# A change to a kernel

A Trainium2 kernel in raw Bass. Each change is traced through the code before it is run; then its result is given, and at the end why.

## The inputs

From the reference program:

~~~python
D_MODEL = 1024
BATCH = 1
SEQ = 128
DEPTH = 2
DEC_BATCH = 1
DEC_SEQ = 512
PAST_LEN = 128
GRID_W = 64
HEAD_DIM = 64
N_RET_HEADS = 8
N_NA_HEADS = 8
RET_WIDTH = N_RET_HEADS * HEAD_DIM
NA_WIDTH = N_NA_HEADS * HEAD_DIM
MIX_WIDTH = RET_WIDTH + NA_WIDTH
IN_WIDTH = 4 * RET_WIDTH + 3 * NA_WIDTH
D_FF = 2816
CONV_W = 3
CHUNK = 128
NA_KH_MAX = 8
NA_KW = 16
NA_QB = 16
NA_KB = 2 * NA_KW
ATTN_QBLOCK = 128
ROPE_BASE = 10000.0
EPS = 1e-6
NEG_INF = -1e9
kernel_name = "hymba_retention_natten_prefix_dit"
_drawn_inputs = setup_inputs
def setup_inputs(seed: int = 0) -> dict:
    key = jax.random.key(seed)
    ks = jax.random.split(key, 24)
    f32 = jnp.float32
    def nrm(k, shape, scale):
        return scale * jax.random.normal(k, shape, f32)
    decay_base = jnp.log(jnp.power(2.0, 5.0 + jnp.arange(N_RET_HEADS, dtype=f32)) - 1.0)
    return {
        'x_prompt': nrm(ks[0], (BATCH, SEQ, D_MODEL), 1.0),
        'x_sample': nrm(ks[1], (DEC_BATCH, DEC_SEQ, D_MODEL), 1.0),
        'c': nrm(ks[2], (DEC_BATCH, D_MODEL), 1.0),
        'cache_na_k': nrm(ks[3], (DEC_BATCH, DEPTH, PAST_LEN, N_NA_HEADS, HEAD_DIM), 1.0),
        'cache_na_v': nrm(ks[4], (DEC_BATCH, DEPTH, PAST_LEN, N_NA_HEADS, HEAD_DIM), 1.0),
        'state_ret_fwd': nrm(ks[5], (DEC_BATCH, DEPTH, N_RET_HEADS, HEAD_DIM, HEAD_DIM), 0.5),
        'state_ret_bwd': nrm(ks[6], (DEC_BATCH, DEPTH, N_RET_HEADS, HEAD_DIM, HEAD_DIM), 0.5),
        'c_ctx': nrm(ks[7], (D_MODEL,), 1.0),
        'ada_w': nrm(ks[8], (DEPTH, D_MODEL, 6 * D_MODEL), 0.5 * D_MODEL ** -0.5),
        'ada_b': nrm(ks[9], (DEPTH, 6 * D_MODEL), 0.02),
        'g_pre_mix': 1.0 + nrm(ks[10], (DEPTH, D_MODEL), 0.05),
        'g_post_mix': 1.0 + nrm(ks[11], (DEPTH, D_MODEL), 0.05),
        'g_pre_ffn': 1.0 + nrm(ks[12], (DEPTH, D_MODEL), 0.05),
        'g_post_ffn': 1.0 + nrm(ks[13], (DEPTH, D_MODEL), 0.05),
        'w_in': nrm(ks[14], (DEPTH, D_MODEL, IN_WIDTH), D_MODEL ** -0.5),
        'ret_decay_fwd': decay_base + nrm(ks[15], (DEPTH, N_RET_HEADS), 0.1),
        'ret_decay_bwd': decay_base + nrm(ks[16], (DEPTH, N_RET_HEADS), 0.1),
        'na_rpb': nrm(ks[17], (DEPTH, N_NA_HEADS, 2 * NA_KH_MAX - 1, 2 * NA_KW - 1), 0.5),
        'w_out': nrm(ks[18], (DEPTH, MIX_WIDTH, D_MODEL), MIX_WIDTH ** -0.5),
        'w_up': nrm(ks[19], (DEPTH, D_MODEL, 2 * D_FF), D_MODEL ** -0.5),
        'conv_w': nrm(ks[20], (DEPTH, CONV_W, 2 * D_FF), CONV_W ** -0.5),
        'conv_b': nrm(ks[21], (DEPTH, 2 * D_FF), 0.02),
        'w_down': nrm(ks[22], (DEPTH, D_FF, D_MODEL), D_FF ** -0.5),
    }
def setup_inputs(seed=0):
    import zlib
    import numpy as np
    out = dict(_drawn_inputs(seed))
    spreads = {}
    factors = {'state_ret_fwd': 8.0, 'state_ret_bwd': 8.0, 'conv_b': 5.187}
    for name, (base, spread) in spreads.items():
        noise = np.random.default_rng([zlib.crc32(name.encode()), seed]).standard_normal(out[name].shape)
        drawn = base * np.exp(spread * noise) if base else spread * noise
        out[name] = jnp.asarray(drawn.astype(out[name].dtype))
    for name, factor in factors.items():
        out[name] = (out[name] * factor).astype(out[name].dtype)
    return out
~~~

## The kernel

This version passes the check below. Parts that the changes do not touch are left out, as marked.

~~~python
from contextlib import ExitStack
import numpy as np
import concourse.bass as bass
from concourse import mybir
F32 = mybir.dt.float32
F32R = mybir.dt.float32r
F16 = mybir.dt.float16
ACT = mybir.ActivationFunctionType
ALU = mybir.AluOpType
AX = mybir.AxisListType
P = 128
D = 1024
DEPTH = 2
CTX = 128
LAT = 512
TOK = CTX + LAT
NT = TOK // P
TH = TOK // 2
GRID_W = 64
ROWS = LAT // GRID_W
DH = 64
H = 8
HP = H // 2
F = 2816
KD = D // P
KF = F // P
W = 512
NB_IN = 7
W_IN_COL = [0, 1, 2, 3, 6, 4, 5]
EPS = 1e-6
NEG = -1e9
BIG = 3.0e38
SCALE = DH ** -0.5
CB = 16
NQB = GRID_W // CB
DIST = 7 * P
SLOTS = 4
ADA = 6 * KD
ADA_FIRST = 2 * KD
G_IN = NB_IN * 4
G_OUT = 2 * 4
G_UP = 2 * KF
DOWN_KT = [(2 * i, 2 * i + 1) for i in range(10)] + [(20,), (21,)]
G_DOWN = 2 * len(DOWN_KT)
GW = G_IN + G_OUT + G_UP + G_DOWN
BIAS_ROUND = 12
GS = ADA + GW
ROUNDS = GS // SLOTS
# ... lines 49 to 51 left out
LEAD_ROUNDS = ADA_FIRST // SLOTS
# ... lines 53 to 55 left out
S_HALF = (G_DOWN + ADA_FIRST) // 2
assert GS % SLOTS == 0 and GW % SLOTS == 0 and S_HALF % SLOTS == 0 and S_DOWN0 + 2 * S_HALF == GS
assert S_UP0 % SLOTS == 0 and W_UP0 % SLOTS == 0 and ADA_FIRST + 4 * NB_IN + 4 == ADA
def stream_in(b, q):
    return 8 * b + (q if q < 2 else q + 2)
def stream_out(q):
    return S_OUT0 + q + 2 * min(q // 2, 2)
def stream_down(q):
    n, i = divmod(q, len(DOWN_KT))
    return S_DOWN0 + S_HALF * n + (i if i < 4 else 2 * i - 3)
def stream_ada(col):
    if col < ADA_FIRST:
        n, i = divmod(col, ADA_FIRST // 2)
        return S_DOWN0 + S_HALF * n + 4 + 2 * i
    b, q = divmod(col - ADA_FIRST, 4)
    return 8 * b + (q + 2 if q < 2 else q + 4)
C_TAP, C_CB, C_AB, C_GM, C_GF, C_PM, C_PF = 0, 132, 176, 224, 232, 240, 248
NPAR = 256
UNITS = [(jb, h) for jb in range(NQB + 1) for h in range(H)]
NBIAS = 5
def key_blocks(jb):
    if jb == NQB:
        return [], 0
    if jb == 0:
        return [1, 0], 3
    if jb == NQB - 1:
        return [NQB - 1, NQB - 2], 0
    return [jb - 1, jb, jb + 1], 1
def build(nc, t):
    with ExitStack() as ctx:
        def sem(name):
            return ctx.enter_context(nc.semaphore(name))
        def sb(name, shape, dt=F32, stack=ctx):
            return stack.enter_context(nc.sbuf_tensor(name, shape, dt))
        x = sb("x", [P, NT, D])
        raw = sb("raw", [P, SLOTS, 1024])
        w_hi = sb("w_hi", [P, SLOTS, 1024], F32R)
        w_lo = sb("w_lo", [P, SLOTS, 1024], F32R)
# ... lines 94 to 125 left out
            m_hi = sb("m_hi", [P, 4, TOK], F32R, s)
            m_lo = sb("m_lo", [P, 4, TOK], F32R, s)
# ... lines 128 to 173 left out
        bank = [ctx.enter_context(nc.psum_tensor(f"bank{i}", [P, 512], F32)) for i in range(8)]
        CTX_BANK = (4, 7)
        PER, PRIME, LEAD = {}, {}, {}
        def counted(name, per, prime=0, lead=0):
            s_ = sem(name)
            PER[s_], PRIME[s_], LEAD[s_] = per, prime, lead
            return s_
# ... lines 181 to 188 left out
        w_used = counted("w_used", GW, 4)
# ... lines 190 to 235 left out
        NU = len(UNITS)
# ... lines 237 to 247 left out
        y_done = counted("y_done", 4 * (NT - 1))
# ... lines 249 to 261 left out
        mlo_done = counted("mlo_done", 2 * KF)
        primed = sem("primed")
        block = ctx.enter_context(nc.Block())
        def stage(eng, layer):
            reg = eng.alloc_register()
            eng.reg_mov(reg, layer)
            return eng.snap(reg, min_val=0, max_val=DEPTH - 1)
        def at(s_, layer, n):
            return layer * PER[s_] + (n + PRIME[s_] + LEAD[s_])
        def full(s, layer):
            return raw_full[s % SLOTS], at(raw_full[s % SLOTS], layer, 16 * (s // SLOTS + 1))
        def freed(s, layer):
            return raw_free[s % SLOTS], at(raw_free[s % SLOTS], layer, s // SLOTS + 1)
        def stream_of(g):
            if g < W_OUT0:
                return stream_in(g // 4, g % 4)
            if g < W_UP0:
                return stream_out(g - W_OUT0)
            return g - W_UP0 + S_UP0 if g < W_DOWN0 else stream_down(g - W_DOWN0)
        halves = [(DH * (h % 2), h // 2) for h in range(H)]
        def in_bank(b, tt):
            return (NT * b + tt) % 7
        def qk_bank(b, tt):
            return (NT * (b + 2) + tt % 2) % 7
        qk_blocks = [0, 1, 5, 6]
        GB_BANKS = [5, 6, 7, 4]
        MIX_BANKS = [3, 4, 5, 6, 3]
        NA_BANKS = [0, 1, 2, 7]
        RET_BANKS = [5, 6, 7, 2, 3]
        out_bank = [[0, 1, 2, 3, 4], [5, 6, 7, 0, 1]]
        @block.sync
        def _(sp_):
            sp_.dma_start(cond[:].rearrange("p c d -> p (c d)"), t["cond"].to_broadcast([P, 2 * D])).then_inc(cond_in, 16)
            sp_.wait_ge(primed, 1)
            def stream(layer, first, last):
                with sp_.Fori(first, last) as r:
                    rnd = r if layer is None else sp_.snap(layer * ROUNDS + r + LEAD_ROUNDS)
                    for s in range(SLOTS):
                        src = t["stream"][s, bass.ds(rnd, 1), :, :].rearrange("o p n -> p (o n)")
                        sp_.wait_ge(raw_free[s], rnd + 1)
                        sp_.dma_start(raw[:, s, :], src).then_inc(raw_full[s], 16)
            stream(None, 0, 1)
            for dst, src in [(ident[:], t["ident"]), (rope[:], t["rope"]), (dist[:], t["dist"]), (qpos[:], t["qpos"]),
                             (kpos[:], t["kpos"]), (masks[:], t["masks"]),
                             (x[:, 0, :], t["xp"]), (x[:, 1:NT, :], t["xs"].rearrange("(i p) d -> p i d", p=P))]:
                sp_.dma_start(dst, src).then_inc(const_in, 16)
            stream(None, 1, LEAD_ROUNDS)
            with sp_.Fori(0, DEPTH) as layer:
                lay = bass.ds(layer, 1)
                for dst, src in [(par[:], t["par"][lay].rearrange("o p n -> p (o n)")),
                                 (dec[:, 0, :], t["dec_f"][lay].to_broadcast([P, H])),
                                 (dec[:, 1, :], t["dec_b"][lay].to_broadcast([P, H])),
                                 (st0[:], t["st0"][lay].rearrange("o p n -> p (o n)")),
                                 (ctx_kT[:], t["ctx_kT"][lay].rearrange("o p n -> p (o n)")),
                                 (ctx_v[:, :, 0:DH], t["ctx_v"][lay].rearrange("o p h d -> (o p) h d"))]:
                    sp_.dma_start(dst, src).then_inc(par_in, 16)
                stream(layer, 0, BIAS_ROUND)
                sp_.dma_start(bias_raw[:], t["bias"][lay].rearrange("o p n -> p (o n)")).then_inc(bias_in, 16)
                sp_.wait_ge(st_done, at(st_done, layer, 1))
                sp_.dma_start(t["st"][lay].rearrange("o p n -> (o p) n"), stt[:]).then_inc(kv_out, 16)
                sp_.wait_ge(in_copied, at(in_copied, layer, 3 * NT))
                sp_.dma_start(t["nv"][lay].rearrange("o p n -> (o p) n"), vn[:, 0, :]).then_inc(kv_out, 16)
                sp_.dma_start(vt[:, 0, :, 0:DH], vn[:, 0, :].rearrange("p (h d) -> p h d", h=H)).then_inc(v_moved, 16)
                for r in range(ROWS):
                    tt, p0 = 1 + r // 2, GRID_W * (r % 2)
                    for jb in range(NQB):
                        sp_.dma_start(vt[CB * r:CB * (r + 1), 1 + jb, :, 0:DH],
                                      vn[p0 + CB * jb:p0 + CB * (jb + 1), tt, :].rearrange("p (h d) -> p h d", h=H)
                                      ).then_inc(v_moved, 16)
                stream(layer, BIAS_ROUND, BIAS_ROUND + 4)
                sp_.wait_ge(in_copied, at(in_copied, layer, 4 * NT + 1))
                sp_.dma_start(t["nk"][lay].rearrange("o p n -> (o p) n"), tm[:, 0, :]).then_inc(kv_out, 16)
                stream(layer, BIAS_ROUND + 4, ROUNDS)
            for tt in range(NT):
                sp_.wait_ge(x_done, DEPTH * 2 * NT + NT + tt + 1)
                dst = t["yp"] if tt == 0 else t["ys"][(tt - 1) * P:tt * P, :]
                sp_.dma_start(dst, x[:, tt, :]).then_inc(y_out, 16)
            sp_.wait_ge(y_out, 16 * NT)
            sp_.wait_ge(kv_out, 16 * 3 * DEPTH)
        @block.gpsimd
        def _(pool):
            for n, (s_, k) in enumerate((s_, k) for s_, k in PRIME.items() if k):
                pool.memset(prime[:, n:n + 1], 0.0).then_inc(s_, k)
            pool.memset(eps[:], EPS).then_inc(primed, 1)
            with pool.Fori(0, DEPTH) as layer:
                pool.wait_ge(bias_in, at(bias_in, layer, 16))
                for e_, part in enumerate([1, 0, 1, 2, 1]):
                    pool.tensor_tensor(
                        bias[:, :, e_, :].rearrange("p h (r c) -> p h r c", c=CB),
                        bias_raw[:].rearrange("p (h r) k -> p h r k", h=H)[:, :, :, part * CB:(part + 1) * CB],
                        masks[:, e_, :].unsqueeze(1).unsqueeze(1).to_broadcast([P, H, ROWS, CB]),
                        ALU.add).then_inc(bias_done, 1)
        MOD_PRE, MOD_ALL = 2, 5
        LG_ABS, LG_ALL = 2, 19
        def tile_done(b, tt, layer):
            if tt < NT - 1:
                return in_done, at(in_done, layer, (NT - 1) * b + tt + 1)
            return w_used, at(w_used, layer, 4 * b + 4)
        def half_done(w, n, tt, layer):
            if tt < NT - 1:
                return y_done, at(y_done, layer, (NT - 1) * (2 * w + n) + tt + 1)
            last = W_DOWN0 + len(DOWN_KT) * (n + 1) if w else W_OUT0 + 4 * (n + 1)
            return w_used, at(w_used, layer, last)
        def kt_free(q, layer):
            n, kt = divmod(q, KF)
            if n == 0 and kt < 4:
                return at(w_used, layer, W_DOWN0)
            if kt >= 4:
                kt -= 4
            else:
                n, kt = 0, max(k for k in range(KF) if k % 4 == kt)
            gi = next(i for i, kts in enumerate(DOWN_KT) if kt in kts)
            return at(w_used, layer, W_DOWN0 + len(DOWN_KT) * n + gi + 1)
        def x_ready(w, tt, layer):
            return at(x_done, layer, NT * w + tt + 1 - NT)
        def width(g):
            return 512 if g >= W_DOWN0 and (g - W_DOWN0) % len(DOWN_KT) >= 10 else 1024
        def blk(ap):
            return ap.rearrange("p (a q) -> p a q", a=4)
        def grid(ap, jb):
            return ap.rearrange("p (r c) -> p r c", c=GRID_W)[:, :, CB * jb:CB * (jb + 1)]
        def tap(i, c, j):
            return par[:, bass.ds(2 * j + (C_TAP + (i * 2 + c % 2) * KF + c // 2), 1)]
        @block.scalar
        def _(act):
# ... lines 387 to 390 left out
            def split_hi(g, layer):
                s, n = stream_of(g), width(g)
                act.wait_ge(*full(s, layer))
                act.wait_ge(w_used, at(w_used, layer, g - 3))
                act.activation(w_hi[:, g % 4, 0:n], raw[:, s % 4, 0:n], ACT.Copy).then_inc(hi_done, 1)
            def pre_norm(w, layer):
                for tt in range(NT):
# ... lines 398 to 412 left out
            def toe_table(h, layer):
                if h >= 2:
                    act.wait_ge(ret_p, at(ret_p, layer, 5 * (h - 1)))
                act.activation(toe[:, h % 2, :], dist[:], ACT.Copy, scale=lg[:, 0, h:h + 1]).then_inc(toe_lin, 1)
                act.wait_ge(toe_min, at(toe_min, layer, h + 1))
                act.activation(toe[:, h % 2, :], toe[:, h % 2, :], ACT.Exp).then_inc(toe_exp, 1)
            def query_decay(a, layer):
                if a >= 2:
                    act.wait_ge(ret_av, at(ret_av, layer, 10 * (a - 1)))
                act.activation(qf[:, a % 2, 0, :], qpos[:, 0, :], ACT.Exp, scale=lgp[:, 0, a:a + 1])
                act.activation(qf[:, a % 2, 1, :], qpos[:, 1, :], ACT.Exp,
                               scale=lgp[:, 1, a:a + 1]).then_inc(qf_exp, 1)
            def pair_out(a, layer):
                act.wait_ge(ret_av, at(ret_av, layer, 10 * (a + 1)))
                act.activation(oT[:, a, 0:LAT], bank[a % 2][:], ACT.Copy).then_inc(ret_oT, 1)
# ... lines 428 to 444 left out
            def gate_rows(w, layer):
                gb = gb_ffn if w else gb_mix
                for i in range(4):
                    act.wait_ge(gb_mm, at(gb_mm, layer, 4 * w + i + 1))
                    act.activation(gb[:, i // 2, (i % 2) * W:(i % 2 + 1) * W], bank[GB_BANKS[i]][:],
                                   ACT.Copy).then_inc(gb_done, 1)
            def half_squares(w, n, layer):
                for tt in range(NT):
                    b = tt if w else out_bank[n][tt]
                    i = 2 * NT * w + NT * n + tt
                    act.wait_ge(*half_done(w, n, tt, layer))
                    act.activation((sq_ffn if w else sq_mix)[:, 0:W], bank[b][:], ACT.Square,
                                   accum_out=ssq[:, n, tt:tt + 1]).then_inc(y_sq, 1)
                    act.wait_ge(y_sq, at(y_sq, layer, i + 1))
                    if n == 1:
                        act.wait_ge(y_base, at(y_base, layer, w + 1))
                        act.activation(std[:, tt:tt + 1], ssq[:, 1, tt:tt + 1], ACT.Sqrt, bias=base[:, tt:tt + 1],
                                       scale=1.0 / D).then_inc(post_std, 1)
            with act.Fori(0, DEPTH) as the_layer:
# ... lines 464 to 523 left out
                for i in range(NU + 6):
                    if i < NU:
                        jb, h = UNITS[i]
                        n = P * len(key_blocks(jb)[0])
                        act.wait_ge(na_m, at(na_m, layer, i + 1))
                        e_ = act.activation(sp[:, i % 4, 0:P], bank[NA_BANKS[i % 4]][:, 0:P], ACT.Exp,
# ... lines 530 to 534 left out
                    if 2 <= i < NU + 2:
                        u = i - 2
                        n = P * (1 + len(key_blocks(UNITS[u][0])[0]))
                        act.wait_ge(na_t, at(na_t, layer, u + 1))
                        if u >= 2:
# ... lines 540 to 555 left out
                for g in range(W_OUT0 + 4, W_OUT0 + 7):
                    split_hi(g, layer)
                half_squares(0, 0, layer)
                split_hi(W_OUT0 + 7, layer)
                half_squares(0, 1, layer)
                layer = stage(act, the_layer)
                pre_norm(1, layer)
                with act.Fori(0, KF // 2) as j:
                    def gate_silu(c):
                        act.wait_ge(conv_done, at(conv_done, layer, 4 * j + c + 1))
                        act.activation(cv[:, c, :], cv[:, c, :], ACT.Silu).then_inc(silu_done, 1)
                    for c in range(4):
                        act.wait_ge(w_used, at(w_used, layer, 4 * j + W_UP0 + c + 1))
                        act.wait_ge(m_done, at(m_done, layer, 2 * j + c // 2 - 1))
                        bias_ = par[:, bass.ds(2 * j + (C_CB + (c % 2) * KF + c // 2), 1)]
                        act.activation(cv[:, c, 0:TH], bank[c][:, 0:TH], ACT.Identity, bias=bias_, scale=tap(1, c, j))
                        act.activation(cv[:, c, TH:TOK], bank[4 + c][:, 0:TH], ACT.Identity, bias=bias_,
                                       scale=tap(1, c, j)).then_inc(tap_mid, 1)
                        act.wait_ge(raw_full[c], at(raw_full[c], layer, 16 * (j + (S_UP0 // 4 + 2))))
                        act.activation(w_hi[:, c, :], raw[:, c, :], ACT.Copy).then_inc(hi_done, 1)
                        if c == 2:
                            gate_silu(1)
                    gate_silu(3)
                layer = stage(act, the_layer)
                for gi in range(G_DOWN):
                    if 2 <= gi and gi + 2 < G_DOWN:
                        split_hi(W_DOWN0 + gi + 2, layer)
                    n, i = divmod(gi, len(DOWN_KT))
                    for kt in DOWN_KT[i]:
                        q = KF * n + kt
                        act.wait_ge(w_used, kt_free(q, layer))
                        act.wait_ge(m_done, at(m_done, layer, kt + 1))
                        act.activation(m_hi[:, kt % 4, :], m[:, kt, :], ACT.Copy).then_inc(mhi_done, 1)
                    if gi == len(DOWN_KT):
                        half_squares(1, 0, layer)
                half_squares(1, 1, layer)
        @block.vector
        def _(dve):
            def split_lo(g, layer):
                s, n = stream_of(g), width(g)
                dve.wait_ge(hi_done, at(hi_done, layer, g + 1))
                dve.tensor_tensor(w_lo[:, g % 4, 0:n], raw[:, s % 4, 0:n], w_hi[:, g % 4, 0:n].bitcast(F32),
                                  ALU.subtract).then_inc(raw_free[s % 4], 1)
            def ada_products(col, src, slot, start):
                dve.tensor_tensor_reduce(ada_sq[:], src, cond[:, 0, :], 1.0, start, ALU.mult, ALU.add,
                                         mod[:, col, 0:1]).then_inc(ada_part, 1)
                dve.tensor_tensor_reduce(src, src, cond[:, 1, :], 1.0, start, ALU.mult, ALU.add,
                                         mod[:, col, 1:2]).then_inc(raw_free[slot], 1)
            def ada(col, layer):
                s = stream_ada(col)
                dve.wait_ge(*full(s, layer))
                n = col - ADA_FIRST if col >= ADA_FIRST else col + ADA - ADA_FIRST
                dve.wait_ge(ada_part, at(ada_part, layer, n))
                ada_products(col, raw[:, s % 4, :], s % 4, 0.0 if col < ADA_FIRST else par[:, C_AB + col:C_AB + col + 1])
            def times_gain(f0, c0, plus):
                return dve.scalar_tensor_tensor(mod[:, f0:f0 + KD, :], mod[:, f0:f0 + KD, :], plus,
                                                par[:, c0:c0 + KD].unsqueeze(2).to_broadcast([P, KD, 2]),
                                                ALU.add, ALU.mult)
            def pre_norm(w, layer):
                for tt in range(NT):
                    i = NT * w + tt
                    dve.wait_ge(pre_std, at(pre_std, layer, i + 1))
# ... lines 618 to 656 left out
            def decays(layer):
                n = LG_ABS
                lg_in = dec[:].rearrange("p a h -> p (a h)")
                T = [lgt[:, i, :] for i in range(4)]
                def after():
                    dve.wait_ge(lg_step, at(lg_step, layer, n))
# ... lines 663 to 723 left out
            def toe_lower(h, layer):
                dve.wait_ge(toe_lin, at(toe_lin, layer, h + 1))
                dve.scalar_tensor_tensor(toe[:, h % 2, :], dist[:], nlg[:, h:h + 1], toe[:, h % 2, :],
                                         ALU.mult, ALU.min).then_inc(toe_min, 1)
            def toe_diagonal(h, layer):
                dve.wait_ge(toe_exp, at(toe_exp, layer, h + 1))
                dve.tensor_tensor(toe[:, h % 2, 3 * P:4 * P], toe[:, h % 2, 3 * P:4 * P], ident[:],
                                  ALU.add).then_inc(toe_done, 1)
            def decay_queries(a, layer):
                dve.wait_ge(qf_exp, at(qf_exp, layer, a + 1))
                dve.tensor_tensor(qf[:, a % 2, :, :], qf[:, a % 2, :, :],
                                  qT[:, a, P:TOK].unsqueeze(1).to_broadcast([P, 2, LAT]), ALU.mult).then_inc(qf_done, 1)
# ... lines 736 to 789 left out
            def post_norm(w, layer):
                gb, y, z = (gb_ffn, y_ffn, zt_ffn) if w else (gb_mix, y_mix, zt)
                dve.wait_ge(gb_done, at(gb_done, layer, 4 * w + 4))
                for tt in range(NT):
                    c, i = (0 if tt == 0 else 1), NT * w + tt
                    dve.wait_ge(post_std, at(post_std, layer, i + 1))
                    dve.reciprocal(rstd[:, tt:tt + 1], std[:, tt:tt + 1]).then_inc(post_rstd, 1)
                    dve.wait_ge(post_rstd, at(post_rstd, layer, i + 1))
                    if tt:
                        dve.wait_ge(x_done, at(x_done, layer, i))
                    src = bank[tt if w else out_bank[1][tt]][:]
                    dve.scalar_tensor_tensor(z[:, 0:W], y[:, tt, :], rstd[:, tt:tt + 1], gb[:, c, 0:W],
                                             ALU.mult, ALU.mult).then_inc(post_y, 1)
                    dve.scalar_tensor_tensor(z[:, W:D], src, rstd[:, tt:tt + 1], gb[:, c, W:D],
                                             ALU.mult, ALU.mult).then_inc(post_y, 1)
                    dve.wait_ge(post_y, at(post_y, layer, 2 * i + 2))
                    dve.tensor_tensor(x[:, tt, :], x[:, tt, :], z[:], ALU.add).then_inc(x_done, 1)
            def first_half(w, layer):
                y = y_ffn if w else y_mix
                for tt in range(NT):
                    dve.wait_ge(y_sq, at(y_sq, layer, 2 * NT * w + tt + 1))
                    dve.tensor_copy(y[:, tt, :], bank[tt][:]).then_inc(y_copied, 1)
                dve.wait_ge(y_sq, at(y_sq, layer, 2 * NT * w + NT))
                dve.tensor_scalar(base[:], ssq[:, 0, :], 1.0 / D, EPS, ALU.mult, ALU.add).then_inc(y_base, 1)
# ... lines 814 to 822 left out
            with dve.Fori(0, DEPTH) as the_layer:
# ... lines 824 to 854 left out
                for tt in range(NT):
                    dve.wait_ge(mix_hi, at(mix_hi, layer, tt + 1))
                    dst = (slice(None), slice(0, HP), slice(tt * P, (tt + 1) * P))
                    dve.tensor_tensor(aT_lo[dst], blk(bank[MIX_BANKS[tt]][:]), aT_hi[dst].bitcast(F32),
                                      ALU.subtract).then_inc(mix_lo, 1)
# ... lines 860 to 862 left out
                for i in range(NU + 6):
                    if i < NU:
                        jb, h = UNITS[i]
                        keys, e0 = key_blocks(jb)
                        n = P * len(keys)
                        dve.wait_ge(na_s, at(na_s, layer, i + 1))
                        if i >= 4:
# ... lines 870 to 873 left out
                        else:
                            dve.tensor_reduce(cmax[:, i % 4, 0:1], bank[NA_BANKS[i % 4]][:, 0:P], AX.X, ALU.max, negate=True)
                            dve.tensor_tensor_reduce(sp[:, i % 4, P:P + n], bank[NA_BANKS[i % 4]][:, P:P + n],
                                                     bias[:, h, e0:e0 + len(keys), :].rearrange("p e k -> p (e k)"),
                                                     -1.0, BIG, ALU.add, ALU.min, cmax[:, i % 4, 1:2]).then_inc(na_c, 1)
                            dve.wait_ge(na_c, at(na_c, layer, i + 1))
# ... lines 880 to 888 left out
                    if 1 <= i <= NU:
                        u = i - 1
                        n = P * (1 + len(key_blocks(UNITS[u][0])[0]))
                        sum_, r_ = esum[:, u % 4, 0:1], 2 * u
                        dve.wait_ge(na_e, at(na_e, layer, u + 1))
# ... lines 894 to 916 left out
                for g in range(W_OUT0 + 4, W_OUT0 + 7):
                    split_lo(g, layer)
                first_half(0, layer)
                split_lo(W_OUT0 + 7, layer)
                post_norm(0, layer)
                layer = stage(dve, the_layer)
                pre_norm(1, layer)
                with dve.Fori(0, KF // 2) as j:
                    for c in range(4):
                        t_ = cv[:, c, :]
                        dve.wait_ge(tap_mid, at(tap_mid, layer, 4 * j + c + 1))
                        for lo, ps_, n in ((0, bank[c], CTX - 1), (CTX, bank[c], TH - CTX), (TH, bank[4 + c], TH - 1)):
                            dve.scalar_tensor_tensor(t_[:, lo + 1:lo + 1 + n], ps_[:, lo % TH:lo % TH + n], tap(0, c, j),
                                                     t_[:, lo + 1:lo + 1 + n], ALU.mult, ALU.add).then_inc(tap_left, 1)
                        dve.wait_ge(tap_left, at(tap_left, layer, 12 * j + 3 * c + 3))
                        for lo, ps_, n in ((1, bank[c], CTX - 1), (CTX + 1, bank[c], TH - CTX - 1), (TH, bank[4 + c], TH)):
                            i_ = dve.scalar_tensor_tensor(t_[:, lo - 1:lo - 1 + n], ps_[:, lo % TH:lo % TH + n], tap(2, c, j),
                                                          t_[:, lo - 1:lo - 1 + n], ALU.mult, ALU.add)
                        i_.then_inc(conv_done, 1)
                        dve.wait_ge(hi_done, at(hi_done, layer, 4 * j + (W_UP0 + 4 + c + 1)))
                        dve.tensor_tensor(w_lo[:, c, :], raw[:, c, :], w_hi[:, c, :].bitcast(F32),
                                          ALU.subtract).then_inc(raw_free[c], 1)
                        if c >= 2:
                            s = c - 2
                            dve.wait_ge(silu_done, at(silu_done, layer, 2 * j + s + 1))
                            dve.tensor_tensor(m[:, bass.ds(2 * j + s, 1), :], cv[:, 2 * s:2 * s + 1, :],
                                              cv[:, 2 * s + 1:2 * s + 2, :], ALU.mult).then_inc(m_done, 1)
                layer = stage(dve, the_layer)
                for gi in range(G_DOWN):
                    if 2 <= gi and gi + 2 < G_DOWN:
                        n, i = divmod(gi + 2, len(DOWN_KT))
                        if i >= 4:
                            ada(ADA_FIRST // 2 * n + i - 4, layer)
                        split_lo(W_DOWN0 + gi + 2, layer)
                    n, i = divmod(gi, len(DOWN_KT))
                    for kt in DOWN_KT[i]:
                        q = KF * n + kt
                        dve.wait_ge(mhi_done, at(mhi_done, layer, q + 1))
                        dve.tensor_tensor(m_lo[:, kt % 4, :], m[:, kt, :], m_hi[:, kt % 4, :].bitcast(F32),
                                          ALU.subtract).then_inc(mlo_done, 1)
                    if gi == len(DOWN_KT):
                        first_half(1, layer)
                post_norm(1, layer)
        @block.tensor
        def _(pe):
            pe.wait_ge(const_in, 16 * 8)
            def mm3(out, lh, ll, rh, rl, start, stop):
                pe.matmul(out, ll, rh, start=start, stop=False)
                pe.matmul(out, lh, rl, start=False, stop=False)
                return pe.matmul(out, lh, rh, start=False, stop=stop)
            def pre_norm_tp(w, layer):
                for k in range(KD):
                    i = KD * w + k
                    if k == 0:
                        pe.wait_ge(diag_done, at(diag_done, layer, NT * w + NT))
                    if k >= 2:
                        pe.wait_ge(norm_mod, at(norm_mod, layer, i - 1))
                    ks = slice(k * P, (k + 1) * P)
                    pe.matmul(bank[CTX_BANK[k % 2]][:, 0:P], x[:, 0, ks], diag[:, 0, :], start=True, stop=True)
                    for tt in range(1, NT):
                        i_ = pe.matmul(bank[5 + k % 2][:, (tt - 1) * P:tt * P], x[:, tt, ks], diag[:, tt, :],
                                       start=True, stop=True)
                    i_.then_inc(norm_tp, 1)
            def qk_transposes(b, tts, layer):
                if tts[0] == 0:
                    if b < 2:
                        pe.wait_ge(rope_done, at(rope_done, layer, NT * (b + 1)))
                    else:
                        pe.wait_ge(in_copied, at(in_copied, layer, NT * (b - 1)))
# ... lines 986 to 993 left out
            def bank_free(b, tt, layer):
# ... lines 995 to 1013 left out
                if b == 1 and tt < 2:
                    pe.wait_ge(norm_mod, at(norm_mod, layer, KD))
                elif n < 2 * NT:
                    pe.wait_ge(rope_done, at(rope_done, layer, n + 1))
                else:
                    pe.wait_ge(in_copied, at(in_copied, layer, n - 2 * NT + 1))
            def in_granule(b, q, layer):
                g = 4 * b + q
                pe.wait_ge(*freed(stream_of(g), layer))
                for tt in range(NT):
                    if q == 0:
                        bank_free(b, tt, layer)
                    out, tok = bank[in_bank(b, tt)], slice(tt * P, (tt + 1) * P)
                    for kk in range(2):
                        k = 2 * q + kk
                        if b == 0 and tt == 0:
                            pe.wait_ge(norm_lo, at(norm_lo, layer, k + 1))
                        i_ = mm3(out[:], aT_hi[:, k, tok], aT_lo[:, k, tok],
                                 w_hi[:, g % 4, kk * W:(kk + 1) * W], w_lo[:, g % 4, kk * W:(kk + 1) * W],
                                 k == 0, k == KD - 1)
                    if tt == NT - 1:
                        i_.then_inc(w_used, 1)
                    elif q == 3:
                        i_.then_inc(in_done, 1)
            def ret_scores(u, layer):
                h, j = divmod(u, 5)
                hs, a = halves[h]
                part = slice(hs, hs + DH)
                if u >= 5:
                    pe.wait_ge(ret_p, at(ret_p, layer, u - 4))
                if j < 4:
                    i_ = pe.matmul(bank[RET_BANKS[j]][:], kT[part, a, P + P * j:2 * P + P * j], qT[part, a, P:TOK],
                                   start=True, stop=True)
                else:
                    i_ = pe.matmul(bank[RET_BANKS[j]][:, 0:P], kT[part, a, 0:P], qT[part, a, 0:P], start=True, stop=True)
                i_.then_inc(ret_s, 1)
            def ret_values(u, layer):
                h, j = divmod(u, 5)
                hs, a = halves[h]
                part = slice(hs, hs + DH)
                out = bank[a % 2][part, :]
                pe.wait_ge(ret_p, at(ret_p, layer, u + 1))
# ... lines 1056 to 1088 left out
            def na_scores(u, layer):
                jb, h = UNITS[u]
                hs, a = halves[h]
                part = slice(hs, hs + DH)
                keys, _ = key_blocks(jb)
                if u >= 4:
# ... lines 1095 to 1100 left out
                pe.matmul(out[:, 0:P], q_, ctx_kT[part, a, :], start=True, stop=True)
                if len(keys) == 3:
                    i_ = pe.matmul(out[:, P:4 * P], q_, kT[part, a, P * jb:P * (jb + 3)], start=True, stop=True)
                else:
                    for n, kb in enumerate(keys):
                        i_ = pe.matmul(out[:, P * (n + 1):P * (n + 2)], q_, kT[part, a, P + P * kb:2 * P + P * kb],
                                       start=True, stop=True)
                i_.then_inc(na_s, 1)
            def na_transposes(u, layer):
                n = 1 + len(key_blocks(UNITS[u][0])[0])
                pe.wait_ge(na_d, at(na_d, layer, u + 1))
                if u >= 2:
                    pe.wait_ge(na_p, at(na_p, layer, u - 1))
                for i in range(n):
                    i_ = pe.transpose(bank[3 + u % 2][:, i * P:(i + 1) * P], sp[:, u % 4, i * P:(i + 1) * P], ident[:])
                i_.then_inc(na_t, 1)
            def na_values(u, layer):
# ... lines 1118 to 1125 left out
                i_ = pe.matmul(out, own, pt[:, u % 2, 0:P], start=True, stop=not keys)
                for n, kb in enumerate(keys):
                    i_ = pe.matmul(out, vt[:, 1 + kb, h, :], pt[:, u % 2, P * (n + 1):P * (n + 2)],
                                   start=False, stop=n == len(keys) - 1)
                i_.then_inc(na_av, 1)
            def gate_rows(w, layer):
                for i in range(4):
                    c, n = i // 2, i % 2
                    for f in range(4):
                        if w and f == 0:
                            pe.wait_ge(gb_done, at(gb_done, layer, i + 1))
                        v_ = mod[:, (5 if w else 2) * KD + 4 * n + f, c:c + 1].to_broadcast([P, P])
                        i_ = pe.matmul(bank[GB_BANKS[i]][:, f * P:(f + 1) * P], v_, ident[:], start=True, stop=True)
                    i_.then_inc(gb_mm, 1)
            with pe.Fori(0, DEPTH) as the_layer:
# ... lines 1141 to 1185 left out
                for q in range(4):
                    g = W_OUT0 + q
                    pe.wait_ge(*freed(stream_of(g), layer))
                    for tt in range(NT):
                        if q == 0 and tt == 4:
                            pe.wait_ge(gb_done, at(gb_done, layer, 8))
                        tok = slice(tt * P, (tt + 1) * P)
                        for kk in range(2):
                            k = 2 * q + kk
                            i_ = mm3(bank[tt][:], aT_hi[:, k, tok], aT_lo[:, k, tok],
                                     w_hi[:, g % 4, kk * W:(kk + 1) * W], w_lo[:, g % 4, kk * W:(kk + 1) * W],
                                     k == 0, k == KD - 1)
                        if tt == NT - 1:
                            i_.then_inc(w_used, 1)
                        elif q == 3:
                            i_.then_inc(y_done, 1)
                for tt in range(NT):
                    tok = slice(tt * P, (tt + 1) * P)
                    if tt >= 3:
                        pe.wait_ge(y_copied, at(y_copied, layer, tt - 2))
                        pe.wait_ge(y_sq, at(y_sq, layer, tt - 2))
                    for q in range(4):
                        g = W_OUT0 + 4 + q
                        if tt == 0:
                            pe.wait_ge(*freed(stream_of(g), layer))
                        for kk in range(2):
                            k = 2 * q + kk
                            i_ = mm3(bank[out_bank[1][tt]][:], aT_hi[:, k, tok], aT_lo[:, k, tok],
                                     w_hi[:, g % 4, kk * W:(kk + 1) * W], w_lo[:, g % 4, kk * W:(kk + 1) * W],
                                     k == 0, k == KD - 1)
                        if tt == NT - 1:
                            i_.then_inc(w_used, 1)
                    if tt < NT - 1:
                        i_.then_inc(y_done, 1)
                layer = stage(pe, the_layer)
                pre_norm_tp(1, layer)
                with pe.Fori(0, KF // 2) as j:
                    pe.wait_ge(norm_mod, at(norm_mod, layer, 2 * KD - 1))
                    for c in range(4):
                        pe.wait_ge(raw_free[c], at(raw_free[c], layer, j + (S_UP0 // 4 + 1)))
                        pe.wait_ge(conv_done, at(conv_done, layer, 4 * j + c - 3))
                        for k in range(KD):
                            if c == 0:
                                pe.wait_ge(norm_lo, at(norm_lo, layer, KD + k + 1))
                            wh, wl = w_hi[:, c, k * P:(k + 1) * P], w_lo[:, c, k * P:(k + 1) * P]
                            outs = ((bank[c][:, 0:TH], slice(0, TH)), (bank[4 + c][:, 0:TH], slice(TH, TOK)))
                            for out, tok in outs:
                                pe.matmul(out, wl, aT_hi[:, k, tok], start=k == 0, stop=False)
                            for out, tok in outs:
                                pe.matmul(out, wh, aT_lo[:, k, tok], start=False, stop=False)
                            for out, tok in outs:
                                i_ = pe.matmul(out, wh, aT_hi[:, k, tok], start=False, stop=k == KD - 1)
                        i_.then_inc(w_used, 1)
                pe.wait_ge(conv_done, at(conv_done, layer, G_UP))
                layer = stage(pe, the_layer)
                with pe.Fori(0, 2) as n:
                    for i, kts in enumerate(DOWN_KT):
                        s = stream_down(i)
                        pe.wait_ge(raw_free[s % 4], at(raw_free[s % 4], layer, S_HALF // 4 * n + (s // 4 + 1)))
                        pe.wait_ge(mlo_done, at(mlo_done, layer, KF * n + (kts[-1] + 1)))
                        for tt in range(NT):
                            if i == 0:
                                pe.wait_ge(y_copied, at(y_copied, layer, NT * n + (tt + 1)))
                                pe.wait_ge(y_sq, at(y_sq, layer, NT * n + (NT + tt + 1)))
                            for kk, kt in enumerate(kts):
                                q = kt % 4
                                tok = slice(tt * P, (tt + 1) * P)
                                i_ = mm3(bank[tt][:], m_hi[:, q, tok], m_lo[:, q, tok],
                                         w_hi[:, i % 4, kk * W:(kk + 1) * W], w_lo[:, i % 4, kk * W:(kk + 1) * W],
                                         kt == 0, kt == KF - 1)
                            if tt == NT - 1:
                                i_.then_inc(w_used, 1)
                            elif i == len(DOWN_KT) - 1:
                                i_.then_inc(y_done, 1)
def bind(nc, arrays, outs):
    a = {n: nc.dram_tensor("in_" + n, v.shape, mybir.dt.from_np(v.dtype), kind="ExternalInput").ap() for n, v in arrays.items()}
    for n, shape in outs.items():
        a[n] = nc.dram_tensor("out_" + n, shape, F32, kind="ExternalOutput").ap()
    return a
def constants():
    f = np.float32
    inv = np.power(f(10000.0), -np.arange(0, 32, 2, dtype=f) / f(32))
    pos = np.arange(LAT)
    cos = np.zeros((LAT, 2, 2, 16), f)
    sin = np.zeros((LAT, 2, 2, 16), f)
    for g, p in enumerate((pos // GRID_W, pos % GRID_W)):
        ang = p[:, None].astype(f) * inv[None, :]
        cos[:, g] = np.cos(ang)[:, None]
        sin[:, g, 0], sin[:, g, 1] = -np.sin(ang), np.sin(ang)
    rope = np.stack([cos.reshape(LAT, DH), sin.reshape(LAT, DH)])
    rope = rope.reshape(2, NT - 1, P, DH).transpose(2, 0, 1, 3)
    p = np.arange(P)
    dist = np.arange(DIST)[None, :] - 3 * P - p[:, None]
    i = np.arange(LAT)
    qpos = np.broadcast_to(np.stack([i + 1, LAT - i])[None], (P, 2, LAT))
    kpos = np.stack([P - 1 - p, p], 1)
    c, k = p[:, None] % CB, np.arange(CB)[None, :]
    half = CB // 2
    ok = np.stack([k < c + half,
                   k - CB >= c - half,
                   (k >= c - half) & (k < c + half),
# ... lines 1287 to 1291 left out
def layout(inp):
# ... lines 1293 to 1299 left out
    for l in range(DEPTH):
# ... lines 1301 to 1304 left out
        for j in range(ADA):
            if j >= ADA_FIRST:
                stream[l, stream_ada(j)] = inp["ada_w"][l][:, j * P:(j + 1) * P].T
            elif l + 1 < DEPTH:
                stream[l, stream_ada(j)] = inp["ada_w"][l + 1][:, j * P:(j + 1) * P].T
            if j < ADA_FIRST and l == 0:
# ... lines 1311 to 1314 left out
        for n in range(2):
            for q in range(4):
                stream[l, stream_out(4 * n + q)] = rows(inp["w_out"][l], 2 * q, 2, n * W)
            for i, kts in enumerate(DOWN_KT):
                stream[l, stream_down(len(DOWN_KT) * n + i), :, 0:len(kts) * W] = rows(inp["w_down"][l], kts[0], len(kts), n * W)
        for j in range(KF):
            for g in range(2):
                stream[l, S_UP0 + 2 * j + g] = cols(inp["w_up"][l], (g * KF + j) * P)
    a["par"] = par.transpose(0, 2, 1)
    rounds = np.concatenate([lead, stream.reshape(-1, P, 1024)])
# ... lines 1325 to 1338 left out
OUTS = {"yp": (CTX, D), "ys": (LAT, D), "nk": (DEPTH, P, W), "nv": (DEPTH, P, W), "st": (DEPTH, P, H * DH)}
def kernel(**inputs):
    import concourse.bacc as bacc
    from concourse.bass_utils import run_bass_kernel_spmd
    nc = bacc.Bacc("TRN2", target_bir_lowering=False, num_devices=1, dynamic_dma_scratch_size=1024)
    arrays = layout({n: np.asarray(v) for n, v in inputs.items()})
    build(nc, bind(nc, arrays, OUTS))
    r = run_bass_kernel_spmd(nc, [{"in_" + n: v for n, v in arrays.items()}], core_ids=[0]).results[0]
    r = {n: r["out_" + n] for n in OUTS}
    st = r["st"].reshape(DEPTH, 2, DH, H, DH).transpose(1, 0, 3, 2, 4)
    nk, nv = (r[n].reshape(1, DEPTH, P, H, DH) for n in ("nk", "nv"))
    return r["yp"][None], r["ys"][None], nk, nv, st[0][None], st[1][None]
~~~

## The check

Each version is built for the chip and then run in the instruction-level simulator with its race detector on. The run must end, and the outputs must be finite and agree with the reference within bounds. A version can fail by a data race, a semaphore race, a deadlock, NaN or inf, wrong values, a read of memory that it has not written, or a refusal by the build. The simulator fills memory that was never written with NaN and refuses most reads of bytes that still belong to an earlier tile.

## Change 1, to the kernel above

~~~diff
--- before.py
+++ after.py
@@ -581,13 +581,13 @@
                     if 2 <= gi and gi + 2 < G_DOWN:
                         split_hi(W_DOWN0 + gi + 2, layer)
                     n, i = divmod(gi, len(DOWN_KT))
+                    if gi == len(DOWN_KT):
+                        half_squares(1, 0, layer)
                     for kt in DOWN_KT[i]:
                         q = KF * n + kt
                         act.wait_ge(w_used, kt_free(q, layer))
                         act.wait_ge(m_done, at(m_done, layer, kt + 1))
                         act.activation(m_hi[:, kt % 4, :], m[:, kt, :], ACT.Copy).then_inc(mhi_done, 1)
-                    if gi == len(DOWN_KT):
-                        half_squares(1, 0, layer)
                 half_squares(1, 1, layer)
         @block.vector
         def _(dve):
@@ -949,13 +949,13 @@
                             ada(ADA_FIRST // 2 * n + i - 4, layer)
                         split_lo(W_DOWN0 + gi + 2, layer)
                     n, i = divmod(gi, len(DOWN_KT))
+                    if gi == len(DOWN_KT):
+                        first_half(1, layer)
                     for kt in DOWN_KT[i]:
                         q = KF * n + kt
                         dve.wait_ge(mhi_done, at(mhi_done, layer, q + 1))
                         dve.tensor_tensor(m_lo[:, kt % 4, :], m[:, kt, :], m_hi[:, kt % 4, :].bitcast(F32),
                                           ALU.subtract).then_inc(mlo_done, 1)
-                    if gi == len(DOWN_KT):
-                        first_half(1, layer)
                 post_norm(1, layer)
         @block.tensor
         def _(pe):
@@ -1238,25 +1238,35 @@
                         i_.then_inc(w_used, 1)
                 pe.wait_ge(conv_done, at(conv_done, layer, G_UP))
                 layer = stage(pe, the_layer)
-                with pe.Fori(0, 2) as n:
-                    for i, kts in enumerate(DOWN_KT):
+                for n in range(2):
+                    by_tile = 3 * n
+                    def down_ready(i):
                         s = stream_down(i)
                         pe.wait_ge(raw_free[s % 4], at(raw_free[s % 4], layer, S_HALF // 4 * n + (s // 4 + 1)))
-                        pe.wait_ge(mlo_done, at(mlo_done, layer, KF * n + (kts[-1] + 1)))
+                        pe.wait_ge(mlo_done, at(mlo_done, layer, KF * n + (DOWN_KT[i][-1] + 1)))
+                    def down_tile(i, tt):
+                        for kk, kt in enumerate(DOWN_KT[i]):
+                            q = kt % 4
+                            tok = slice(tt * P, (tt + 1) * P)
+                            i_ = mm3(bank[tt][:], m_hi[:, q, tok], m_lo[:, q, tok],
+                                     w_hi[:, i % 4, kk * W:(kk + 1) * W], w_lo[:, i % 4, kk * W:(kk + 1) * W],
+                                     kt == 0, kt == KF - 1)
+                        if tt == NT - 1:
+                            i_.then_inc(w_used, 1)
+                        elif i == len(DOWN_KT) - 1:
+                            i_.then_inc(y_done, 1)
+                    for i in range(len(DOWN_KT) - by_tile):
+                        down_ready(i)
                         for tt in range(NT):
                             if i == 0:
                                 pe.wait_ge(y_copied, at(y_copied, layer, NT * n + (tt + 1)))
                                 pe.wait_ge(y_sq, at(y_sq, layer, NT * n + (NT + tt + 1)))
-                            for kk, kt in enumerate(kts):
-                                q = kt % 4
-                                tok = slice(tt * P, (tt + 1) * P)
-                                i_ = mm3(bank[tt][:], m_hi[:, q, tok], m_lo[:, q, tok],
-                                         w_hi[:, i % 4, kk * W:(kk + 1) * W], w_lo[:, i % 4, kk * W:(kk + 1) * W],
-                                         kt == 0, kt == KF - 1)
-                            if tt == NT - 1:
-                                i_.then_inc(w_used, 1)
-                            elif i == len(DOWN_KT) - 1:
-                                i_.then_inc(y_done, 1)
+                            down_tile(i, tt)
+                    for tt in range(NT):
+                        for i in range(len(DOWN_KT) - by_tile, len(DOWN_KT)):
+                            if tt == 0:
+                                down_ready(i)
+                            down_tile(i, tt)
 def bind(nc, arrays, outs):
     a = {n: nc.dram_tensor("in_" + n, v.shape, mybir.dt.from_np(v.dtype), kind="ExternalInput").ap() for n, v in arrays.items()}
     for n, shape in outs.items():
~~~

### Trace

1. The hunks in order.
   - ACT: in the `gi` loop, `half_squares(1, 0, layer)` at `gi == 12` moves ahead of the two `m_hi` copies. It touches `sq_ffn`, `ssq`, banks 0 to 4, `y_sq`, `y_done` and `mhi_done`.
   - DVE: `first_half(1, layer)` at `gi == 12` moves ahead of the two `m_lo` subtractions. It touches `y_ffn`, `base`, `y_copied`, `y_base` and `mlo_done`.
   - PE: `pe.Fori(0, 2)` becomes a Python loop with helpers `down_ready` and `down_tile`. For n = 1, `by_tile = 3`, so granules 9, 10 and 11 run tile by tile. It touches banks 0 to 4, `m_hi/m_lo`, `w_hi/w_lo`, `raw_free`, `mlo_done`, `w_used` and `y_done`.

2. Constants. G_IN = 28, G_OUT = 8, G_UP = 44 and G_DOWN = 24, so W_DOWN0 = 80, GW = 104, and 80 % 4 = 0. `DOWN_KT` has 12 entries; S_HALF = (24 + 16) / 2 = 20, which is 5 rounds.

3. ACT at gi = 12. First comes `split_hi(94)`, which waits for `w_used` at `g - 3` = 91, meaning down granules 0 to 10 are done. Then `half_squares(1, 0)` waits for `y_done` at 4*2 + tt + 1 for tiles 0 to 3, and for `w_used` at 80 + 12 = 92 for tile 4. Can PE finish granule 11 of n = 0 without anything ACT now issues later? It needs `mlo_done` at 22 (kt 21, copied at gi = 11) and the weights of g = 91 (split at gi = 9). Both precede gi = 12 on both engines, so no cycle forms. The later copies of kt 0 and 1 for n = 1 wait through `kt_free`: kt 0 maps to 20, granule 10, value 91; kt 1 maps to 21, granule 11, value 92. Both are already met once the squares finish.

4. DVE at gi = 12. `split_lo(94)` needs `hi_done` at 95, which ACT posts before its squares. The possible `ada` at i = 14 - 12 = 2 is skipped because `i >= 4` is false. `first_half(1)` then waits for `y_sq` at 10 + tt + 1, posted by `half_squares(1, 0)`. ACT's squares with n = 0 do not enter the `if n == 1` branch, so they do not wait for `y_base`. DVE then waits for `mhi_done` at 23, which ACT posts after its squares. The chain ACT, DVE, ACT, DVE moves one way.

5. PE at the start of n = 1. `down_ready(0)` waits for `mlo_done` at 22 + 2 = 24, now posted after `first_half(1)`. Does `first_half(1)` need anything PE does after that wait? It needs only granule 11 of n = 0, already issued. The per-tile waits `y_copied` at 5 + tt + 1 and `y_sq` at 10 + tt + 1 remain at `i == 0`, ahead of the `kt == 0` matmul that restarts bank tt. The overwrite of a bank is therefore still ordered after ACT's square and DVE's copy.

6. Do the moved operations overwrite anything still wanted? DVE's last read of `ssq[:, 0, :]` was in `first_half(0)`; ACT waited on that call's `y_base` in `half_squares(0, 1)`. `base` was last read by ACT's Sqrt; DVE waited on `post_std` in `post_norm(0)`. The allocations of `y_ffn` and `sq_ffn` are in omitted lines. In both versions those buffers are written at gi = 12 with copies of `m`, `m_hi` and `m_lo` continuing from gi = 13, and the granule-11 wait shows PE has finished every conv and first-half matmul. The move only exchanges them with the slot-0 and slot-1 copies, whose buffers continue in use afterwards.

7. PE, n = 0. `by_tile = 0`: the first loop is range(12) and the second is range(12, 12), empty. The matmuls, waits and increments equal the old trip. `layer` remains the snapped register; `KF * n` and `S_HALF // 4 * n` become integers. `down_ready` and `down_tile` are called within the iteration that defines them, and `i_` is assigned inside `down_tile` before use.

8. PE, n = 1, granules 0 to 8 run as before. In the tail at tt = 0 the sequence is ready(9), tile, ready(10), tile, ready(11), tile; then tt = 1 to 4 run 9, 10, 11 each. All three granules must be resident together. Weights use slots 9 % 4 = 1, 2 and 3. The `m` operands are kt 18, 19, 20, 21 in slots 2, 3, 0, 1. There are no collisions.

9. Can the producers supply granules 10 and 11 before granule 9 reports `w_used`? `split_hi(102)` waits for 99, granules through n = 1, i = 6. `split_hi(103)` waits for 100, through i = 7. The copies of kt 18 and 19 map to kt 14 and 15, granule 7, value 100. Those of kt 20 and 21 map to kt 16 and 17, granule 8, value 80 + 12 + 8 + 1 = 101. PE posts 101 at granule 8, the last granule in the ordinary order. No producer waits for 102 or more, so the suspected deadlock closes. With four tail granules the last copies would have been stuck; three just fits.

10. `raw_free` in the tail. `stream_down` offsets are 15, 17 and 19, in slots 3, 1 and 3; granules 9 and 11 share slot 3 in consecutive rounds, with round counts 4 and 5 relative to the half's base. DVE splits 103 at gi = 21, with no wait on PE's tail, and SP refills raw slots from `raw_free` alone. The counts are met. The weights read are also protected: the next reuse of slots 1 to 3 is next-layer g = 1, 2, 3, which `split_hi` delays until `w_used` covers granules 9, 10 and 11 (104 + g - 3).

11. `w_used` is incremented only when `tt == NT - 1`, so in the tail its three increments come at tt = 4, in order 9, 10, 11. Each follows the last read of its granule. `y_done` rises on `i == 11` for tt = 0 to 3, once each; totals stay 24 and 4 for the half. The Trainium skill's TensorE page says matmuls start and complete in program order, so the earlier tiles' reads are covered too.

12. PSUM. Each tile has its own bank; `start` occurs at kt = 0 and `stop` at kt = 21, so reordering across tiles leaves each bank's sum in the same kt order. ACT's square of bank 0 now overlaps PE writing bank 1 for longer. The Trainium skill's PSUM page says a collision needs the same bank and quadrant; these banks differ. DVE reads bank tt only after `post_std` i + 1, hence after ACT's square of that tile.

13. Longer overlap of `half_squares(1, 1)` and `post_norm(1)` with PE reads. They write `sq_ffn`, `ssq`, `std`, `rstd`, `zt_ffn` and `x`; PE's tail reads only the four `m` slots and weight slots 1 to 3. The omitted allocation of `zt_ffn` cannot be checked. ACT cannot enter the next layer before tile 4's wait on `w_used` at 104, and DVE's last tile waits on that square, so next-layer compute writes to shared space follow all PE reads. SP's next-layer loads depend on `raw_free`, unaffected by the tail.

14. Weighing. No wait lost its producer, and no buffer or bank gained an unordered writer in the printed lines. The riskiest new access is PE reading `m` slots 0 and 1 (kt 20 and 21) while granule 9 is unreported; `kt_free` closes it, since those copies require granule 8 only and nothing overwrites them within the layer. The remaining doubt is the omitted allocation lines. The forecast is a pass.

Verdict before the run: it passes the check (chance of passing: 93 in 100).

### Result

The version passed the check.

## Why change 1 passed

A near version deadlocked:

~~~text
DeadlockException: Deadlock detected!
simulate(): machine quiescent with 47 timeline(s) still parked — deadlock:
  core 0 I-1968: parked on SemWait { wait: SyncWait { sync_type: semaphore, id: 114, ant_name: Some("w_used"), wait_mode: sem_ge_reg, wait_value: None, wait_reg: Some("Activation_tmp_1965") }, receive_overhead_ns: 8 }
  core 0 I-337: parked on SemWait { wait: SyncWait { sync_type: semaphore, id: 116, ant_name: Some("bias_in"), wait_mode: sem_ge_reg, wait_value: None, wait_reg: Some("Pool_tmp_334") }, receive_overhead_ns: 35 }
[cut]
~~~

From that version to this one:

~~~diff
--- before.py
+++ after.py
@@ -1239,5 +1239,6 @@
                 pe.wait_ge(conv_done, at(conv_done, layer, G_UP))
                 layer = stage(pe, the_layer)
-                with pe.Fori(0, 2) as n:
+                for n in range(2):
+                    by_tile = 3 * n
                     def down_ready(i):
                         s = stream_down(i)
@@ -1255,5 +1256,5 @@
                         elif i == len(DOWN_KT) - 1:
                             i_.then_inc(y_done, 1)
-                    for i in range(len(DOWN_KT) - 3):
+                    for i in range(len(DOWN_KT) - by_tile):
                         down_ready(i)
                         for tt in range(NT):
@@ -1263,5 +1264,5 @@
                             down_tile(i, tt)
                     for tt in range(NT):
-                        for i in range(len(DOWN_KT) - 3, len(DOWN_KT)):
+                        for i in range(len(DOWN_KT) - by_tile, len(DOWN_KT)):
                             if tt == 0:
                                 down_ready(i)
~~~

The place most easily broken is the by-tile tail. There PE posts no `w_used` for granule 9, 10 or 11 until tile 4, yet at tile 0 it already waits in `down_ready(11)` for `mlo_done`. Whatever ACT must do before copying kt 21 may therefore need only granules up to 8.

`by_tile = 3 * n` keeps this true. In half 1, ACT's last weight split is `split_hi(103)` at gi = 21, needing 100. The guard `gi + 2 < G_DOWN` removes the split at gi = 22 and 23, and the copies of kt 20 and 21 need 101, which granule 8 posts.

The near version used the tail in half 0 too. There, at gi = 11, ACT meets `split_hi(93)`, which waits for `w_used` at 90, granule 9's increment. That comes only at tile 4, while PE at tile 0 needs `mlo_done` at 22, from the kt 21 copy ACT issues after that split. ACT waits on PE and PE on ACT.

The message shows an Activation register wait on `w_used`, I-1968; likely this split. The Pool wait on `bias_in` is likely a consequence. The rule comes from the code: an engine's own wait order, with semaphore values posted late. The passing version runs half 0 granule by granule, so 90 is posted before granule 11 is needed.

The trace in hindsight. The forecast was right. Step 9 decided it: the last splits need 99 and 100, the last copies 100 and 101, and granule 8 posts 101. Step 7 added that half 0 is unchanged, though no step said that three tail granules in half 0 would block at `split_hi(93)`.

Step 11 is false in "totals stay 24 and 4 for the half": `w_used` rises 12 times in a half and 24 over both; `y_done` rises 4 times.

Steps 6 and 13 left the allocations of `y_ffn`, `sq_ffn` and `zt_ffn` open, being left-out lines. The pass under the race detector settles that doubt for the simulator; a chip run was not run.

To carry over. When a matmul loop is reordered so that several granules release their buffers only at the end, list each producer wait that precedes the last granule's operands, separately for every half, including splits done ahead for the next half. None of these values may depend on a release that comes only at the end of the reordered part.
